# A change to a kernel

A Trainium2 kernel in raw Bass. Each change is traced through the code before it is run; then its result is given, and at the end why.

## The inputs

From the reference program:

~~~python
D_MODEL = 1024
BATCH = 1
SEQ = 512
DEPTH = 2
PLE_DIM = 256
A_HEADS = 8
A_HEAD_DIM = 64
IDX_HEADS = 4
IDX_DIM = 64
TOPK_MAX = 256
B_HEADS = 8
B_NOPE = 64
B_ROPE = 32
B_V = 64
Q_LORA = 384
KV_LORA = 256
C_CH = 512
CONV_W = 31
N_BRANCH = 3
BRANCH_W = 512
FF = (8 * D_MODEL + 3 * 256 - 1) // (3 * 256) * 256
ROPE_THETA = 10000.0
Q_BLOCK = 128
LN_EPS = 1e-5
RMS_EPS = 1e-6
ALPHA = (2 * DEPTH) ** 0.25
OUT_SCALE = (8 * DEPTH) ** -0.25
IN_SIZES = (A_HEADS * A_HEAD_DIM, A_HEAD_DIM, A_HEAD_DIM,
            IDX_HEADS * IDX_DIM, IDX_DIM, IDX_HEADS,
            Q_LORA, KV_LORA, B_ROPE,
            2 * C_CH,
            N_BRANCH * D_MODEL)
IN_SPLITS = tuple(int(v) for v in np.cumsum(IN_SIZES)[:-1])
N_IN = int(sum(IN_SIZES))
kernel_name = "hybrid_dsa_mla_conformer_deepnorm"
_drawn_inputs = setup_inputs
def setup_inputs(seed: int = 0) -> dict:
    key = jax.random.key(seed)
    ks = jax.random.split(key, 24)
    f32 = jnp.float32
    nrm = lambda k, shp, sc: jax.random.normal(k, shp, f32) * sc
    L, D = DEPTH, D_MODEL
    offset = jax.random.randint(ks[2], (BATCH, 1), 0, SEQ, dtype=jnp.int32)
    return {
        "x": nrm(ks[0], (BATCH, SEQ, D), 1.0),
        "p": nrm(ks[1], (DEPTH, BATCH, SEQ, PLE_DIM), 1.0),
        "positions": offset + jnp.arange(SEQ, dtype=jnp.int32)[None, :],
        "w_in": nrm(ks[3], (L, D, N_IN), D ** -0.5),
        "b_gate": nrm(ks[4], (L, N_BRANCH, D), 0.02),
        "q_norm_g": 1.0 + nrm(ks[5], (L, Q_LORA), 0.02),
        "w_uq": nrm(ks[6], (L, Q_LORA, B_HEADS * (B_NOPE + B_ROPE)), Q_LORA ** -0.5),
        "kv_norm_g": 1.0 + nrm(ks[7], (L, KV_LORA), 0.02),
        "w_ukv": nrm(ks[8], (L, KV_LORA, B_HEADS * (B_NOPE + B_V)), KV_LORA ** -0.5),
        "conv_w": nrm(ks[9], (L, CONV_W, C_CH), CONV_W ** -0.5),
        "conv_b": nrm(ks[10], (L, C_CH), 0.02),
        "conv_ln_g": 1.0 + nrm(ks[11], (L, C_CH), 0.02),
        "conv_ln_b": nrm(ks[12], (L, C_CH), 0.02),
        "w_branch": nrm(ks[13], (L, N_BRANCH, BRANCH_W, D), BRANCH_W ** -0.5 * OUT_SCALE),
        "w_out": nrm(ks[14], (L, D, D), D ** -0.5 * OUT_SCALE),
        "ln1_g": 1.0 + nrm(ks[15], (L, D), 0.02),
        "ln1_b": nrm(ks[16], (L, D), 0.02),
        "w_ffn_in": nrm(ks[17], (L, D, 2 * FF), D ** -0.5),
        "w_ffn_out": nrm(ks[18], (L, FF, D), FF ** -0.5 * OUT_SCALE),
        "w_ple_gate": nrm(ks[19], (L, D, D), D ** -0.5),
        "w_ple_proj": nrm(ks[20], (L, PLE_DIM, D), PLE_DIM ** -0.5 * OUT_SCALE),
        "ln2_g": 1.0 + nrm(ks[21], (L, D), 0.02),
        "ln2_b": nrm(ks[22], (L, D), 0.02),
    }
def setup_inputs(seed=0):
    import zlib
    import numpy as np
    out = dict(_drawn_inputs(seed))
    spreads = {}
    factors = {'b_gate': 8.0,
     'q_norm_g': 8.0,
     'w_uq': 3.286,
     'kv_norm_g': 8.0,
     'conv_b': 8.0,
     'conv_ln_g': 8.0,
     'conv_ln_b': 8.0}
    for name, (base, spread) in spreads.items():
        noise = np.random.default_rng([zlib.crc32(name.encode()), seed]).standard_normal(out[name].shape)
        drawn = base * np.exp(spread * noise) if base else spread * noise
        out[name] = __import__('jax').numpy.asarray(drawn.astype(out[name].dtype))
    for name, factor in factors.items():
        out[name] = (out[name] * factor).astype(out[name].dtype)
    return out
~~~

## The kernel

This version passes the check below. Parts that the changes do not touch are left out, as marked.

~~~python
from contextlib import ExitStack
import numpy as np
import concourse.bass as bass
from concourse import mybir
ALU = mybir.AluOpType
ACT = mybir.ActivationFunctionType
F32 = mybir.dt.float32
F32R = mybir.dt.float32r
I32 = mybir.dt.int32
P = 128
D = 1024
S = 512
L = 2
NT = S // P
DK = D // P
PLE = 256
AH, AD = 8, 64
IH, ID = 4, 64
TOPK = min(256, S // 4)
BH, BN, BR, BV = 8, 64, 32, 64
BQ = BN + BR
# ... lines 22 to 24 left out
FF = (8 * D + 3 * 256 - 1) // (3 * 256) * 256
# ... lines 26 to 28 left out
ALPHA = float((2 * L) ** 0.25)
# ... lines 30 to 42 left out
N_IN = C_GATE + 3 * D
# ... lines 44 to 47 left out
GROUP_K = {"idx": DK, "cq": DK, "ckv": DK, "qa": DK, "uq": QL // P, "ukv": KVL // P}
# ... lines 49 to 52 left out
T_GATE = T_U + 6 + 4
# ... lines 54 to 63 left out
TILES = T_FO + PARTS * DK
assert TILES % 4 == 0
TILE = 1024
LEAD = 3
WS = 4
STAT = (0, 6)
FILL, FILL_BANK = ((3, 0, 0), (6, 3, 9)), (7, 4)
# ... lines 71 to 77 stand in the diff
START = 1
PAR, _at = {}, 0
for _n, _c in (("bg", 3 * DK), ("cw", CK * CW), ("gq", 3), ("gkv", 2), ("cb", CK), ("clg", CK), ("clb", CK),
               ("l1g", DK), ("l1b", DK), ("l2g", DK), ("l2b", DK)):
    PAR[_n] = _at
    _at += _c
NPAR = _at
HALVED = PAR["gq"]
UNITS = 2 * AH * NT
# ... lines 87 to 93 left out
PT = 3 * P
Y_SPLIT = {57 + c: c for c in range(4)}
KA_SLOT = 8
SELECT_ROUNDS, SELECT_FRONT = TOPK // 8, 12
SELECT = [(k, part, qt) for k in range(SELECT_ROUNDS) for part in range(2) for qt in range(NT - 1, 0, -1)]
SELECT_LATE = SELECT[6 * SELECT_FRONT:]
LATE_SLOT = 2
KEEP_SLOT = LATE_SLOT + len(SELECT_LATE) // 2
# ... lines 102 to 118 left out
    steps = [("rope", 0), ("prep", ("B", 0)), ("prep keys", ("B", 0))]
# ... lines 120 to 167 left out
HALF = S // 2
# ... lines 169 to 235 left out
FRONT = [("tile", t) for t in range(T_CONV)] + [("scratch", n) for n in range(4)] + [("tile", T_CONV)]
FRONT += [("scratch", n) for n in range(4, SCRATCH_T)] + [("tile", T_CONV + 1)]
for _q, _after in enumerate(([("tile", T_CONV + 2)], [("first half", T_CONV + 3)], [("tile", T_CONV + 3)])):
    FRONT += [("scratch", SCRATCH_T + IH * _q + _h) for _h in range(IH)] + _after
FRONT += [("tile", t) for t in range(T_U, T_GATE)]
CONV_PLACE = {}
# ... lines 242 to 248 stand in the diff
VS_FI = VS_LN1 + V_LN1
V_FI = NR + NG + 3 * (NS - NG)
VS_LN2 = VS_FI + V_FI
V_LAYER = VS_LN2 + V_LN2
class Steps:
    def __init__(self, engine, semaphore):
# ... lines 255 to 257 left out
    def done(self, instruction):
        instruction.then_inc(self.semaphore, 1)
        self.n += 1
    def wait(self, back=0):
        self.engine.wait_ge(self.semaphore, self.base + (self.n - back))
    def end(self, name, n):
        assert self.n == n, f"{name} has {self.n} steps"
def build(nc, x_t, ple_t, pos, freq, weights, params, out):
    with ExitStack() as ctx:
# ... lines 267 to 269 left out
        def sem(name):
            return ctx.enter_context(nc.semaphore(name))
# ... lines 272 to 276 left out
        ident = sb("ident", 73728, [P, P])
        ones_d = sb("ones_d", 74240, [P, P])
# ... lines 279 to 346 left out
        sums = [sb("sums0", A0 + 34816, [P, 2, S]), sb("sums1", A0 + 106496, [P, 2, S])]
        sq = [sb("sq0", A0 + 55296, [P, 2, S]), sb("sq1", A0 + 110592, [P, 2, S])]
# ... lines 349 to 353 left out
        eps_ln = small[:, 24:25]
        warm = small[:, 25:26]
        mean4, var4, scale4 = small[:, 48:52], small[:, 52:56], small[:, 56:60]
# ... lines 357 to 361 left out
        psum = ctx.enter_context(nc.psum_tensor("banks", [P, 8, 512], F32))
# ... lines 363 to 389 left out
        conv_added, csq_added, yb_low = sem("conv_added"), sem("csq_added"), sem("yb_low")
        y_high, y_low, branch_out, merged, merged_high, merged_low = (
            sem("y_high"), sem("y_low"), sem("branch_out"), sem("merged"), sem("merged_high"), sem("merged_low"))
        u_ready, shift_sum, shift_ready, shifted, squared, sum_ready, sq_summed = (
            sem("u_ready"), sem("shift_sum"), sem("shift_ready"), sem("shifted"), sem("squared"), sem("sum_ready"),
            sem("sq_summed"))
        scaled, residual_ready = sem("scaled"), sem("residual_ready")
# ... lines 397 to 402 stand in the diff
            sem("mean_copied"), sem("scale_copied"), sem("centered_out"), sem("scaled_out"))
        p_high, p_low, pp_out, gated, h_done, ffn_th, ffn_s, ffn_high = (
            sem("p_high"), sem("p_low"), sem("pp_out"), sem("gated"), sem("h_done"), sem("ffn_th"), sem("ffn_s"),
            sem("ffn_high"))
        raw2_loaded = [sem("raw2_loaded0"), sem("raw2_loaded1")]
        x_raw = sem("x_raw")
# ... lines 409 to 445 left out
        block = ctx.enter_context(nc.Block())
        @block.sync
        def _(sp):
# ... lines 449 to 466 left out
            for layer in range(L):
# ... lines 468 to 481 left out
        @block.gpsimd
        def _(pool):
            nc.gpsimd.memset(ident[:], 0.0).then_inc(zeroed, 1)
            nc.gpsimd.memset(causal[:], 0.0).then_inc(zeroed, 1)
            nc.gpsimd.memset(ones_d[:], 1.0 / D).then_inc(consts_ready, 1)
            nc.gpsimd.memset(eps_ln, LN_EPS).then_inc(consts_ready, 1)
# ... lines 488 to 490 left out
            nc.gpsimd.affine_select(out=ident[:], in_=ident[:], compare_op=ALU.not_equal, fill=1.0, base=0,
# ... lines 492 to 494 left out
            def low(t, first):
                pool.wait_ge(hi_ready, first + (t + 1))
                nc.gpsimd.tensor_tensor(wl[:, t % WS, :], wraw[:, t % 2, :], wh[:, t % WS, :].bitcast(F32),
                                        ALU.subtract).then_inc(lo_ready, 1)
            pool.wait_ge(hi_ready, 1)
            nc.gpsimd.tensor_tensor(wl[:, 0, FIRST:TILE], wraw[:, 0, FIRST:TILE], wh[:, 0, FIRST:TILE].bitcast(F32),
                                    ALU.subtract).then_inc(lo_ready, 1)
# ... lines 502 to 518 left out
            def add_blocks(total, block, layer, j, ready, base, done):
# ... lines 520 to 522 left out
                nc.gpsimd.tensor_tensor(total[:], block(0) if j == 1 else total[:], block(j), ALU.add).then_inc(done, 1)
            for layer in range(L):
# ... lines 525 to 570 left out
                for _, (what, n) in FFN_POOL:
                    kind, j = FFN_UNITS[n]
                    pool.wait_ge(unit_high, layer * NU + (n + 1))
                    nc.gpsimd.tensor_tensor(ring(wl, n), raw_unit(kind, j), ring(wh, n).bitcast(F32),
                                            ALU.subtract).then_inc(a11_low if kind == "a11" else lo_ready, 1)
                tiles(layer, T_FO, TILES)
            pool.wait_ge(u_ready, L * 16 + 2)
            pool.wait_ge(mean_copied, 1)
            for j in POOL_OUT:
                nc.gpsimd.tensor_tensor(u[:, j], u[:, j], sq[1][:, 0], ALU.subtract).then_inc(centered_out, 1)
            pool.wait_ge(scale_copied, 1)
            for k, j in enumerate(POOL_OUT):
                pool.wait_ge(centered_out, k + 1)
                nc.gpsimd.tensor_tensor(u[:, j], u[:, j], sq[1][:, 1], ALU.mult).then_inc(scaled_out, 1)
# ... lines 585 to 596 left out
        @block.scalar
        def _(act):
# ... lines 599 to 604 left out
            nc.scalar.activation(warm, eps_ln, ACT.Copy).then_inc(warmed, 1)
            def high(t, first):
                act.wait_ge(tile_used, first + (max(t - WS + 1, 0) + START))
                act.wait_ge(raw_loaded[t % 2], 16 * (first // TILES * RAWS + raw_count(t)))
                nc.scalar.activation(wh[:, t % WS, :], wraw[:, t % 2, :], ACT.Copy).then_inc(hi_ready, 1)
            def gate(t, first, bank, dst, bias, done):
                act.wait_ge(tile_used, first + (t + 1 + START))
                nc.scalar.activation(dst, psum[:, bank, :], ACT.Tanh, scale=0.5, bias=bias).then_inc(done, 1)
            def attention(layer, first):
# ... lines 614 to 616 left out
                def rope_keys():
                    arrived("rope", 0)
                    bank = BANK_AT[("rope", 0, "")]
                    nc.scalar.activation(k_h[BN:BQ, 0, :], psum[BN:BQ, bank, :], ACT.Copy).then_inc(rope_high, 1)
                    nc.scalar.activation(k_h[BN:BQ, 1, :], psum[BN:BQ, bank, :], ACT.Copy).then_inc(turn_out, 1)
                def prepare(which):
# ... lines 623 to 628 left out
                    if mixer == "A":
                        nc.scalar.activation(q_h[0:AD, n % 2, :], psum[0:AD, bank, :], ACT.Copy)
                        nc.scalar.activation(q_l[AD:P, n % 2, :], psum[AD:P, bank, :], ACT.Copy).then_inc(turn_out, 1)
                    else:
                        nc.scalar.activation(q_h[0:BQ, n % 2, :], psum[0:BQ, bank, :], ACT.Copy).then_inc(turn_out, 1)
                def prepare_keys(which):
# ... lines 635 to 637 left out
                    nc.scalar.activation(k_h[0:BN, n % 2, :], psum[0:BN, bank, :], ACT.Copy).then_inc(turn_out, 1)
                    nc.scalar.activation(ukv_r[:, :, n * P:n * P + BN], ukv[:, :, n * P + BN:n * P + P],
                                         ACT.Copy).then_inc(v_high, 1)
                def exponentials(n):
                    w = width(n % NT)
                    act.wait_ge(masked, units + (n + 1))
                    nc.scalar.activation(pbuf[:, n % 3, 0:w], pbuf[:, n % 3, 0:w], ACT.Exp, scale=-1.0,
                                         bias=nmax[:, n % 4:n % 4 + 1],
                                         accum_out=psums[:, n % 8:n % 8 + 1]).then_inc(exp_ready, 1)
                def probabilities(n):
                    p = pbuf[:, n % 3, 0:width(n % NT)]
                    act.wait_ge(rinv_ready, units + (n + 1))
                    nc.scalar.activation(p, p, ACT.Copy, scale=rinv[:, n % 2:n % 2 + 1]).then_inc(prob_ready, 1)
                def turned_probabilities(n):
# ... lines 652 to 657 left out
                    nc.scalar.activation(dst, src, ACT.Copy).then_inc(turn_out, 1)
                def value_part(hd):
# ... lines 660 to 663 left out
                    nc.scalar.activation(low_part[own, :], psum[other, BANK_AT[("value", hd, "")], :],
                                         ACT.Copy).then_inc(part_out, 1)
                for kind, n in STEPS:
# ... lines 667 to 687 left out
                    if kind == "slot" and n == KA_SLOT:
                        nc.scalar.activation(ka_h[:], ka_t[:], ACT.Copy).then_inc(ka_high, 1)
                        nc.scalar.activation(idx_r[:, :, G_VA - AD:G_VA], h_idx[:, :, G_VA:G_VA + AD],
                                             ACT.Copy).then_inc(va_high, 1)
                    if kind == "slot" and n in Y_SPLIT:
# ... lines 693 to 696 left out
                        nc.scalar.activation(yh[1][:, c], yb[:, c], ACT.Copy).then_inc(y_high, 1)
            def squares(layer, n, j):
# ... lines 699 to 701 left out
                else:
                    act.wait_ge(u_ready, x0 + (j + 1 + 2))
                if j >= 3:
                    act.wait_ge(sq_summed, layer * 14 + (7 * n + (j - 2 if j <= IN_BANK else j - 1)))
                dst = sums[n][:, 1] if j == 0 else sq[n][:, j % 2] if j < IN_BANK else psum[:, 0, :]
                nc.scalar.activation(dst, u[:, j], ACT.Square).then_inc(squared, 1)
# ... lines 708 to 715 stand in the diff
                                     bias=column(("l1b", "l2b")[n], j)).then_inc(x_high, 1)
            def biased(layer, j):
                act.wait_ge(x_ready, layer * 16 + (DK + j + 1))
                nc.scalar.activation(u[:, j], u[:, j], ACT.Identity, bias=column("l1b", j)).then_inc(x_raw, 1)
            def input_high(j):
                act.wait_ge(x_loaded[j], 16)
                nc.scalar.activation(xh[:, j], u[:, j], ACT.Copy).then_inc(x_high, 1)
            act.wait_ge(raw_loaded[0], 16)
            nc.scalar.activation(wh[:, 0, 0:FIRST], wraw[:, 0, 0:FIRST], ACT.Copy).then_inc(first_high, 1)
            input_high(0)
            nc.scalar.activation(wh[:, 0, FIRST:TILE], wraw[:, 0, FIRST:TILE], ACT.Copy).then_inc(hi_ready, 1)
# ... lines 727 to 734 left out
            for layer in range(L):
                first = layer * TILES
                for kind, n in FRONT:
                    if kind == "first half":
                        continue
                    if kind == "tile":
# ... lines 741 to 752 left out
                        if n in tile_group:
                            g, k = tile_group[n]
                            name, ncol, _, tiles = TOKEN_GROUPS[g]
                            if k == tiles - 1:
                                act.wait_ge(tile_used, first + (n + 1 + START))
                                for b in range(NT):
                                    nc.scalar.activation(group_dst[name][:, b, col[g]:col[g] + ncol],
                                                         psum[:, 4 * (g % 2) + b, 0:ncol],
                                                         ACT.Copy).then_inc(group_out, 1)
# ... lines 762 to 766 left out
                        if n == 5:
                            act.wait_ge(roped_idx, layer * 2 + 2)
                            for w, c in ((0, G_KI), (1, G_KA)):
                                src = h_idx[:, :, c:c + AD].unsqueeze(2).to_broadcast([P, NT, 2, AD])
                                nc.scalar.activation(kdup[:, w].rearrange("p t (r d) -> p t r d", r=2), src,
                                                     ACT.Copy).then_inc(dup_ready, 1)
                        if n in (7, 9):
                            src, c, nn = (h_cq, QL, 0) if n == 7 else (h_ckv, KVL, NT)
                            for b in range(NT):
                                act.wait_ge(group_out, layer * OUTS + (8 if n == 7 else 12))
                                act.wait_ge(ssq_ready, layer * 8 + (nn + b + START))
                                nc.scalar.activation(relu[:, 0, 0:c], src[:, b, 0:c], ACT.Square,
                                                     accum_out=ssq[:, nn + b:nn + b + 1]).then_inc(ssq_ready, 1)
                        if n == 11:
                            act.wait_ge(var_rms, layer * 2 + 2)
                            nc.scalar.activation(rms, rms, ACT.Sqrt).then_inc(sd_rms, 1)
                    else:
                        bank = n % 4
                        act.wait_ge(scratch_ready, layer * SCRATCH + (n + 1))
                        if n < 4:
                            dst = (qi_t[:, 0], qi_t[:, 1], ki_t[:], ka_t[:])[n]
                            nc.scalar.activation(dst, psum[:, bank, :], ACT.Copy).then_inc(scratch_act, 1)
                        elif n < SCRATCH_T:
                            if n == 4:
                                act.wait_ge(par_loaded, layer * 16 + 16)
                            nc.scalar.activation(ch[:, n - 4], psum[:, bank, :], ACT.Copy,
                                                 scale=column("gq", n - 4)).then_inc(scratch_act, 1)
                        else:
# ... lines 795 to 797 left out
                            nc.scalar.activation(relu[:, k % 2, 0:w], psum[:, bank, 0:w], ACT.Relu,
                                                 scale=ID ** -0.5).then_inc(scratch_act, 1)
                attention(layer, first)
                act.wait_ge(value_out, layer * HEADS + HEADS)
                for c in range(4):
                    nc.scalar.activation(yh[0][:, c], ya[:, c], ACT.Copy).then_inc(y_high, 1)
                for j in range(CK):
                    act.wait_ge(centered_c, layer * CK + (j + 1))
                    nc.scalar.activation(csq[:, j], conv(j), ACT.Square).then_inc(squared_c, 1)
                def swish(j):
                    if j < CK:
# ... lines 809 to 811 left out
                        nc.scalar.activation(th_z[j % 2][:], conv(j), ACT.Tanh, scale=0.5).then_inc(th_ready, 1)
                    if j >= 1:
                        act.wait_ge(y2_ready, layer * CK + j)
                        nc.scalar.activation(yh[2][:, j - 1], conv(j - 1), ACT.Copy, scale=0.5).then_inc(y_high, 1)
                for q in range(12):
                    high(T_BR + q + LEAD, first)
                    if q == 1:
                        act.wait_ge(stat_ready, layer * 2 + 2)
                        nc.scalar.activation(rstd_c[:], psum[:, 1, :], ACT.Sqrt, scale=float(D // CC),
                                             bias=eps_ln).then_inc(sd_c, 1)
# ... lines 822 to 824 left out
                    if q >= 8:
                        for c in range(2):
                            n = 2 * (q - 8) + c
                            act.wait_ge(merged, layer * DK + (n + 1))
                            nc.scalar.activation(mh[:, n], gb[:, n], ACT.Copy, scale=0.5).then_inc(merged_high, 1)
                act.wait_ge(ple_loaded, layer * 16 + 16)
                act.wait_ge(tile_used, first + (T_OUT + START))
                nc.scalar.activation(ph[:], praw[:], ACT.Copy).then_inc(p_high, 1)
                def scale(j):
                    if j >= 4:
                        act.wait_ge(residual_ready, layer * DK + (j - 3))
                    nc.scalar.activation(psum[:, 4 + j % 4, :], xh[:, j].bitcast(F32), ACT.Copy,
                                         scale=ALPHA).then_inc(scaled, 1)
                act.wait_ge(branch_out, layer * 24 + 24)
                for j in range(4):
                    scale(j)
                for k in range(DK):
                    high(T_OUT + k + LEAD, first)
                    for j in {0: (4, 5), 2: (6, 7)}.get(k, ()):
                        scale(j)
                    for j in range(3) if k == 4 else (3, 4) if k == 5 else range(k - 1, k) if k > 5 else ():
                        squares(layer, 0, j)
                squares(layer, 0, DK - 1)
                deviation(layer, 0)
                high(T_PP + LEAD, first)
                def embedding_out(q):
                    act.wait_ge(tile_used, first + (T_PP + q + 1 + START))
                    for c in range(2):
                        nc.scalar.activation(pp[:, 2 * q + c], psum[:, 4 + 2 * (q % 2) + c, :], ACT.Copy,
                                             scale=0.5).then_inc(pp_out, 1)
# ... lines 855 to 864 left out
                def ffn(what, n):
                    at = layer * NS
                    used = layer * NU + 1
                    if what == "high":
# ... lines 869 to 883 left out
                        nc.scalar.activation(ring(wh, n), raw_unit(kind, j), ACT.Copy).then_inc(unit_high, 1)
# ... lines 885 to 889 left out
                    elif what == "t high":
                        act.wait_ge(t_made, layer * T_MADE[T4] + T_MADE[n])
                        nc.scalar.activation(t_hi[:, n], t_raw[:, n], ACT.Copy,
                                             scale=-1.0 if n in (T2, T4) else 1.0).then_inc(t_high, 1)
                    elif what == "gate":
                        gate(T_R + 2 * n, first, R_BANKS[n][0], th[:, n, :], 0.0, ffn_th)
                    elif what == "hidden high":
                        act.wait_ge(ffn_s, layer * NR + (n + 1))
                        nc.scalar.activation(hh[:, n, :], th[:, n, :], ACT.Copy, scale=0.5).then_inc(ffn_high, 1)
                    elif what == "m1":
# ... lines 900 to 902 left out
                        nc.scalar.activation(m1[:], psum[:, A_BANK[n % 2], 0:HALF], ACT.Copy).then_inc(m1_copied, 1)
                    elif what == "m7":
# ... lines 905 to 907 left out
                        nc.scalar.activation(m7[:], psum[:, E_BANK, 0:HALF], ACT.Copy).then_inc(m7_copied, 1)
                    elif what == "u2":
# ... lines 910 to 912 left out
                        nc.scalar.activation(u2[:], psum[:, A_BANK[n % 2], 0:HALF], ACT.Copy).then_inc(u2_copied, 1)
                    elif what == "th first" and n < NG:
                        act.wait_ge(c11_ready, at + (n + 1))
                        act.wait_ge(c21_ready, at + (n + 1))
                        nc.scalar.activation(psum[:, G_BANK, :], psum[:, G_BANK, :], ACT.Tanh,
                                             scale=0.5).then_inc(th_first, 1)
                    elif what == "th second" and n < NG:
                        act.wait_ge(c22_ready, at + (n + 1))
                        act.wait_ge(unit_used, used + UNIT_AT[("s4", n)])
                        nc.scalar.activation(psum[:, A_BANK[n % 2], :], psum[:, A_BANK[n % 2], :], ACT.Tanh,
                                             scale=0.5).then_inc(th_second, 1)
                    elif what == "th first":
# ... lines 925 to 927 left out
                        nc.scalar.activation(th_half[0], psum[:, G_BANK, 0:HALF], ACT.Tanh,
                                             scale=0.5).then_inc(th_first, 1)
                    elif what == "high first":
# ... lines 931 to 934 left out
                        nc.scalar.activation(hh[:, n - NG + NR, 0:HALF], psum[:, G_BANK, 0:HALF], ACT.Copy,
                                             scale=-0.5).then_inc(high_first, 1)
                    elif what == "th second":
                        act.wait_ge(unit_used, used + UNIT_AT[("s4", n)])
                        nc.scalar.activation(th_half[1], psum[:, A_BANK[n % 2], 0:HALF], ACT.Tanh,
                                             scale=0.5).then_inc(th_second, 1)
                    elif what == "high second":
                        act.wait_ge(product_second, at + (n + 1))
                        nc.scalar.activation(hh[:, n - NG + NR, HALF:S], psum[:, A_BANK[n % 2], 0:HALF], ACT.Copy,
                                             scale=-0.5).then_inc(high_second, 1)
                def high_tile(t):
                    act.wait_ge(raw_loaded[t % 2], 16 * (layer * RAWS + raw_count(t)))
                    nc.scalar.activation(wh[:, t % WS, :], wraw[:, t % 2, :], ACT.Copy).then_inc(hi_ready, 1)
# ... lines 948 to 950 left out
                for k in range(PARTS * DK):
                    if k == 0:
                        ffn("tile", LEAD)
                    elif T_FO + k + LEAD < TILES or layer < L - 1:
                        high(T_FO + k + LEAD, first)
                    for j in SQUARES_AT.get(k, ()):
                        squares(layer, 1, j)
                squares(layer, 1, DK - 1)
                deviation(layer, 1)
                if layer < L - 1:
                    high(LEAD, first + TILES)
                    for j in range(DK):
# ... lines 963 to 971 stand in the diff
                            ins = nc.scalar.activation(u[:, j], u[:, j], ACT.Identity, scale=column("l2g", j),
                                                       bias=column("l2b", j))
                        else:
                            act.wait_ge(z_ready, layer * 16 + (DK + j + 1))
                            ins = nc.scalar.activation(u[:, j], u[:, j], ACT.Identity, bias=column("l2b", j))
                        ins.then_inc(z_full, 1)
        @block.tensor
        def _(pe):
# ... lines 980 to 985 left out
            def project(t, first, src_h, src_l, nk, outs, ready=None, ks=None, waits=True):
# ... lines 987 to 992 left out
                for c, bank in enumerate(outs):
                    for k in ks:
                        if ready is not None and c == 0:
                            ready(k)
                        last = three(psum[:, bank, :], h[:, k, c * P:c * P + P], lw[:, k, c * P:c * P + P],
                                     src_h[:, k], src_l[:, k], k == 0, k == nk - 1)
                if ks[-1] == nk - 1:
                    last.then_inc(tile_used, 1)
            def group(t, layer, first):
# ... lines 1002 to 1018 left out
                for kk in range(min(nk, GROUP_K[name] - nk * part)):
# ... lines 1020 to 1024 left out
                    for b in range(NT):
# ... lines 1026 to 1029 left out
                        last = nc.tensor.matmul(o, tl_, h[:, kk], start=False, stop=(k == GROUP_K[name] - 1))
                last.then_inc(tile_used, 1)
            def scratch(n, layer):
# ... lines 1033 to 1043 left out
                if n < SCRATCH_T:
                    for b in range(NT):
# ... lines 1046 to 1053 left out
                        last = nc.tensor.transpose(psum[:, n % 4, b * P:b * P + P], src, ident[:])
                else:
                    qt, h = logit(n)
                    rows = slice(ID * (h % 2), ID * (h % 2) + ID)
                    last = nc.tensor.matmul(psum[:, n % 4, 0:width(qt)], qi_t[rows, h // 2, qt * P:qt * P + P],
                                            ki_t[rows, 0:width(qt)], start=True, stop=True)
                last.then_inc(scratch_ready, 1)
            def attention(layer, first):
# ... lines 1062 to 1073 left out
                def turn_blocks(kind, n, part, blocks, rows):
                    bank = bank_for(kind, n, part)
                    for b, src in enumerate(blocks):
                        last = nc.tensor.transpose(psum[0:rows, bank, b * P:b * P + P], src, ident[:])
                    last.then_inc(turned, 1)
# ... lines 1079 to 1106 left out
                def value(hd):
# ... lines 1108 to 1118 left out
                    for i, (b, pt) in enumerate(passes):
                        v = ukv_r[:, b, hd * P:hd * P + P] if hd < BH else idx_r[:, b, G_VA - AD:G_VA + AD]
                        last = nc.tensor.matmul(psum[:, bank, P * b:S], v, pt[:, (PT + P) * b:PT * b + S],
                                                start=(i == 0), stop=(i == len(passes) - 1))
                    last.then_inc(value_ready, 1)
                pe.wait_ge(roped_u, layer * 2 + 2)
                for kind, n in STEPS:
                    if kind == "part":
# ... lines 1127 to 1132 left out
                        last = three(psum[:, 6 + t % 2, :], wh[:, (T_GATE + t) % WS, c], wl[:, (T_GATE + t) % WS, c],
                                     xh[:, k], xl[:, k], k == 0, k == DK - 1)
                        if k == DK - 1:
                            last.then_inc(tile_used, 1)
# ... lines 1137 to 1152 left out
            def down(t, part, first, bank, start, stop):
                arrived(t, first)
                blocks = min(DK, FK - part * DK)
                for b in range(blocks):
                    k, c = part * DK + b, slice(b * P, b * P + P)
                    last = three(psum[:, bank, :], wh[:, t % WS, c], wl[:, t % WS, c], hh[:, k], hl[:, k],
                                 start and b == 0, stop and b == blocks - 1)
                last.then_inc(tile_used, 1)
            def shift(layer, n):
                pe.wait_ge(shift_sum, layer * 2 + (n + 1))
                nc.tensor.matmul(psum[:, 0, :], ones_d[:], sums[n][:, 0], start=True, stop=True).then_inc(shift_ready, 1)
            def fill(n, bank):
# ... lines 1165 to 1189 stand in the diff
                if c == 0:
                    arrived(T_PP + q, first)
                    if q == 0:
                        pe.wait_ge(p_low, layer + 1)
                    if q >= 2:
                        pe.wait_ge(pp_out, layer * DK + 2 * (q - 1))
                h = wh[:, q % WS, 0:4 * P].rearrange("p (k n) -> p k n", k=2)
                lw = wl[:, q % WS, 0:4 * P].rearrange("p (k n) -> p k n", k=2)
                for k in range(2):
                    last = three(psum[:, 4 + 2 * (q % 2) + c, :], h[:, k, c * P:c * P + P], lw[:, k, c * P:c * P + P],
                                 ph[:, k], pl[:, k], k == 0, k == 1)
                if c == 1:
                    last.then_inc(tile_used, 1)
# ... lines 1203 to 1205 left out
            for _ in range(14):
                nc.tensor.matmul(psum[:, 7, 0:P], ones_d[:], ident[:], start=True, stop=True)
            pe.sem_inc(passed, 1)
            for layer in range(L):
# ... lines 1210 to 1230 left out
                nc.tensor.matmul(psum[:, 0, :], ones_d[:], conv_sum[:], start=True, stop=True).then_inc(stat_ready, 1)
                for q in range(12):
# ... lines 1233 to 1237 left out
                    if q == 2:
                        pe.wait_ge(csq_added, layer * (CK - 1) + (CK - 1))
                        nc.tensor.matmul(psum[:, 1, :], ones_d[:], csq_sum[:], start=True,
# ... lines 1241 to 1250 left out
                def side_by_side(t, bank, src_h, src_l, ready):
                    for c in range(2):
                        arrived(t + c, first)
                    for kk in range(DK):
                        ready(kk)
                        cols = slice(kk * P, kk * P + P)
                        for c in range(2):
                            last = three(psum[:, bank + c, :], wh[:, (t + c) % WS, cols], wl[:, (t + c) % WS, cols],
                                         src_h[:, kk], src_l[:, kk], kk == 0, kk == DK - 1)
                            if kk == DK - 1:
                                last.then_inc(tile_used, 1)
# ... lines 1262 to 1283 left out
                def unit(i):
# ... lines 1285 to 1321 left out
                    for k in range(KH):
# ... lines 1323 to 1327 left out
                        last = three(psum[:, bank, 0:HALF], ring(wh, i)[:, c], ring(wl, i)[:, c], tok_h, tok_l,
# ... lines 1329 to 1346 left out
        def _(dve):
# ... lines 1348 to 1421 left out
            def attention(layer, last_conv_input):
                units, turns = layer * UNITS, layer * TURNS
                acc = psum[:, 5, :]
                def mask(n):
                    qt = n % NT
                    w = width(qt)
                    bias = causal[:, S - w:S] if n < UNITS // 2 or qt == 0 else keep_bias[:, wide(qt):wide(qt) + w]
                    scale = BQ ** -0.5 if n < UNITS // 2 else AD ** -0.5
# ... lines 1430 to 1458 left out
                def tap(j, k):
# ... lines 1460 to 1468 left out
                    else:
                        steps.wait(back=0)
# ... lines 1471 to 1474 left out
                def lows(kind, which):
                    if kind == "rope":
                        bank = BANK_AT[("rope", 0, "")]
                        dve.wait_ge(turn_out, turns + (TURN_AT[("rope", 0, "")] + 1))
                        for b in range(2):
                            ins = v.tensor_tensor(k_l[BN:BQ, b, :], psum[BN:BQ, bank, :],
                                                  k_h[BN:BQ, b, :].bitcast(F32), ALU.subtract)
# ... lines 1482 to 1487 left out
                    if mixer == "A":
                        v.tensor_tensor(q_h[AD:P, n % 2, :], psum[0:AD, bank, :], q_h[0:AD, n % 2, :].bitcast(F32),
                                        ALU.subtract)
                        v.tensor_tensor(q_l[0:AD, n % 2, :], psum[AD:P, bank, :], q_l[AD:P, n % 2, :].bitcast(F32),
                                        ALU.subtract).then_inc(qk_low, 1)
                        return
                    rows, hi, lo = (BQ, q_h, q_l) if part == "q" else (BN, k_h, k_l)
                    v.tensor_tensor(lo[0:rows, n % 2, :], psum[0:rows, bank, :], hi[0:rows, n % 2, :].bitcast(F32),
                                    ALU.subtract).then_inc(qk_low, 1)
                    if part == "k" and n == 0:
                        dve.wait_ge(v_high, layer * BH + 1)
                        v.tensor_tensor(ukv_r[:, :, BN:P], ukv[:, :, BN:P], ukv_r[:, :, 0:BN].bitcast(F32),
                                        ALU.subtract).then_inc(v_first, 1)
# ... lines 1501 to 1506 left out
                steps.wait()
                for slot in range(UNITS + NORM_LAG):
# ... lines 1509 to 1514 left out
                    late = SELECT_LATE[k:k + 2] if k >= 0 else []
# ... lines 1516 to 1531 left out
                steps.end("V_ATTN", V_ATTN)
            def norm(layer, n, start, tile):
                x0, g, b = layer * 16 + 8 * n, ("l1g", "l2g")[n], ("l1b", "l2b")[n]
                last = n == 1 and layer == L - 1
                total, squares = sums[n][:, 0], sums[n][:, 1]
# ... lines 1537 to 1541 left out
                def add_square(j):
# ... lines 1543 to 1545 left out
                    block = sq[n][:, j % 2] if j < IN_BANK else psum[:, 0, :]
                    v.tensor_tensor(squares, squares, block, ALU.add).then_inc(sq_summed, 1)
                start(0)
                start(1)
                for j in range(4):
                    arrive(j)
                    if j == 1:
                        dve.wait_ge(u_ready, x0 + (2 + 2))
                        v.tensor_tensor(total, u[:, 0], u[:, 1], ALU.add).then_inc(shift_sum, 1)
# ... lines 1555 to 1568 left out
                steps.done(v.scalar_tensor_tensor(in_bank, psum[:, 0, :], -8.0, total, ALU.mult, ALU.add))
                dve.wait_ge(shifted, layer * 8 + (4 * n + 4))
                for j in range(2, DK):
# ... lines 1572 to 1575 left out
                    steps.wait()
                    if j < DK - 1:
                        steps.done(v.tensor_tensor(in_bank, in_bank, u[:, j], ALU.add))
                    else:
                        v.tensor_tensor(total, total, psum[:, 2 + j % 2, :], ALU.add).then_inc(sum_ready, 1)
                    if j == DK - 2:
                        steps.wait()
# ... lines 1583 to 1611 stand in the diff
                    if j < mine:
                        if last and j == 1:
                            dve.wait_ge(scale_copied, 1)
                        if j >= EARLY:
                            steps.wait(back=min(EARLY - 1, mine - 1 - j))
                        v.scalar_tensor_tensor(u[:, j], u[:, j], column(g, j), scale, ALU.mult,
                                               ALU.mult).then_inc(z_ready, 1)
                        if j + EARLY < mine:
                            center(j + EARLY)
                    i = j - (n == 0)
                    if 0 <= i < DK and not last:
                        dve.wait_ge(x_high, x0 + (DK + i + 1))
                        v.scalar_tensor_tensor(xl[:, i], u[:, i], column(b, i), xh[:, i].bitcast(F32), ALU.add,
                                               ALU.subtract).then_inc(x_ready, 1)
            dve.sem_inc(passed, 1)
            for layer in range(L):
# ... lines 1628 to 1639 left out
                rope(h_cq[:, :, QL:QL + BR].unsqueeze(2), 1, BR // 2, AD // 2, key_rope.unsqueeze(2), roped_u,
# ... lines 1641 to 1645 left out
                steps.done(v.reciprocal(rms, rms))
                steps.wait()
# ... lines 1648 to 1658 left out
                def c_lows(n):
                    dve.wait_ge(scratch_act, layer * SCRATCH + (n + 1))
                    v.scalar_tensor_tensor(cl[:, n - 4], psum[:, n % 4, :], column("gq", n - 4),
                                           ch[:, n - 4].bitcast(F32), ALU.mult, ALU.subtract).then_inc(c_low, 1)
# ... lines 1663 to 1691 left out
                steps.wait()
# ... lines 1693 to 1702 left out
                steps.wait()
                steps.end("V_FRONT", V_FRONT)
# ... lines 1705 to 1709 left out
                for j in range(CK):
                    v.scalar_tensor_tensor(conv(j), psum[:, 0, :], -float(D // CC), conv(j), ALU.mult,
                                       ALU.add).then_inc(centered_c, 1)
                for c in range(4):
                    dve.wait_ge(y_high, layer * 12 + (5 + c))
                    v.tensor_tensor(yl[0][:, c], ya[:, c], yh[0][:, c].bitcast(F32), ALU.subtract).then_inc(y_low, 1)
                def branch(q):
# ... lines 1717 to 1733 left out
                    if br == 2:
                        for c in range(2):
                            n = 2 * pair + c
                            dve.wait_ge(merged_high, layer * DK + (n + 1))
                            v.scalar_tensor_tensor(ml[:, n], gb[:, n], 0.5, mh[:, n].bitcast(F32), ALU.mult,
                                                   ALU.subtract).then_inc(merged_low, 1)
                def standardise(j):
                    steps.done(v.tensor_tensor(conv(j), conv(j), rstd_c[:], ALU.mult))
                    steps.wait()
# ... lines 1743 to 2007 left out
~~~

## The check

Each version is built for the chip and then run in the instruction-level simulator with its race detector on. The run must end, and the outputs must be finite and agree with the reference within bounds. A version can fail by a data race, a semaphore race, a deadlock, NaN or inf, wrong values, a read of memory that it has not written, or a refusal by the build. The simulator fills memory that was never written with NaN and refuses most reads of bytes that still belong to an earlier tile.

## Change 1, to the kernel above

~~~diff
--- before.py
+++ after.py
@@ -71,7 +71,7 @@
 FIRST = 452
 POOL_OUT = (7, 6)
 OUT_ORDER = (0, 1, 7, 2, 6, 3, 4, 5)
-EARLY = 2
+EARLY = 1
 SQUARES_AT = {4 * PARTS + 1: (0, 1), 4 * PARTS + 2: (2,), 5 * PARTS: (3, 4), 6 * PARTS: (5,), 7 * PARTS: (6,)}
 IN_BANK = 5
 TOTAL_BANK = (6, 5)
@@ -242,7 +242,7 @@
 for _j in range(CK):
     for _v in range(2):
         CONV_PLACE[(T_CONV if _j < 2 else T_U + 2) + 2 * _j + _v] = (_j, _v)
-V_FRONT, V_ATTN, V_CONV, V_LN1, V_LN2 = 127 - len(SELECT_LATE), 109 + len(SELECT_LATE), 5, 22, 22
+V_FRONT, V_ATTN, V_CONV, V_LN1, V_LN2 = 127 - len(SELECT_LATE), 109 + len(SELECT_LATE), 5, 19, 19
 VS_ATTN = V_FRONT
 VS_CONV = VS_ATTN + V_ATTN
 VS_LN1 = VS_CONV + V_CONV
@@ -397,6 +397,7 @@
         mean_ready, sq_ready, var_ready, warmed, sd_ready, diag_ready, spread, mean_spread = (
             sem("mean_ready"), sem("sq_ready"), sem("var_ready"), sem("warmed"), sem("sd_ready"), sem("diag_ready"),
             sem("spread"), sem("mean_spread"))
+        mean_squared = sem("mean_squared")
         z_ready, x_high, x_ready, z_full = (
             sem("z_ready"), sem("x_high"), sem("x_ready"), sem("z_full"))
         mean_copied, scale_copied, centered_out, scaled_out = (
@@ -708,8 +709,10 @@
             def deviation(layer, n):
                 act.wait_ge(warmed, layer * 2 + (n + 1 + START))
                 nc.scalar.activation(warm, eps_ln, ACT.Sqrt).then_inc(warmed, 1)
+                act.wait_ge(mean_spread, layer * 2 + (n + 1))
+                nc.scalar.activation(sums[n][:, 0], psum[:, STAT[n] + 1, :], ACT.Square).then_inc(mean_squared, 1)
                 act.wait_ge(var_ready, layer * 2 + (n + 1))
-                nc.scalar.activation(var4, var4, ACT.Sqrt, bias=eps_ln).then_inc(sd_ready, 1)
+                nc.scalar.activation(sums[n][:, 1], sums[n][:, 1], ACT.Sqrt, bias=eps_ln).then_inc(sd_ready, 1)
             def norm_high(layer, n, j):
                 act.wait_ge(z_ready, layer * 16 + (8 * n + j + 1))
                 nc.scalar.activation(xh[:, j], u[:, j], ACT.Identity,
@@ -963,9 +966,9 @@
                         norm_high(layer, 1, j)
                 else:
                     act.wait_ge(mean_spread, layer * 2 + 2)
-                    nc.scalar.activation(sq[1][:, 0], psum[:, STAT[1], :], ACT.Copy).then_inc(mean_copied, 1)
+                    nc.scalar.activation(sq[1][:, 0], psum[:, STAT[1] + 1, :], ACT.Copy).then_inc(mean_copied, 1)
                     act.wait_ge(z_ready, layer * 16 + (DK + 1))
-                    nc.scalar.activation(sq[1][:, 1], psum[:, STAT[1] + 1, :], ACT.Copy).then_inc(scale_copied, 1)
+                    nc.scalar.activation(sq[1][:, 1], psum[:, STAT[1], :], ACT.Copy).then_inc(scale_copied, 1)
                     for j in OUT_ORDER:
                         if j in POOL_OUT:
                             act.wait_ge(scaled_out, POOL_OUT.index(j) + 1)
@@ -1165,25 +1168,17 @@
                 for _ in range(n):
                     nc.tensor.matmul(psum[:, bank, 0:P], ones_d[:], ident[:], start=True, stop=True)
             def norm(layer, n, before=None, between=None):
-                mean, scale, by_mean, by_square = [psum[:, b, :] for b in (STAT[n], STAT[n] + 1, STAT[n] + 1, 2)]
-                def by_token(bank, block):
-                    for b in range(NT):
-                        last = nc.tensor.matmul(bank[:, b:b + 1], block[:, b * P:b * P + P], ones_d[:, 0:1], start=True,
-                                                stop=True)
-                    return last
+                mean, mean_square = psum[:, STAT[n] + 1, :], psum[:, STAT[n], :]
                 if before is not None:
                     before()
                 fill(FILL[n][0], FILL_BANK[n])
                 pe.wait_ge(sum_ready, layer * 2 + (n + 1))
-                by_token(by_mean, sums[n][:, 0]).then_inc(mean_ready, 1)
+                nc.tensor.matmul(mean, ones_d[:], sums[n][:, 0], start=True, stop=True).then_inc(mean_spread, 1)
                 pe.wait_ge(sq_summed, layer * 14 + 7 * (n + 1))
-                by_token(by_square, sums[n][:, 1]).then_inc(sq_ready, 1)
-                nc.tensor.matmul(mean, ones_d[:], sums[n][:, 0], start=True, stop=True).then_inc(mean_spread, 1)
+                nc.tensor.matmul(mean_square, ones_d[:], sums[n][:, 1], start=True, stop=True).then_inc(sq_ready, 1)
                 if between is not None:
                     between()
                 fill(FILL[n][1], FILL_BANK[n])
-                pe.wait_ge(diag_ready, layer * 2 + (n + 1))
-                nc.tensor.matmul(scale, ones_d[:], sums[n][:, 1], start=True, stop=True).then_inc(spread, 1)
                 if layer < L - 1 or n == 0:
                     fill(FILL[n][2], FILL_BANK[n])
             def embedding(q, c, layer, first):
@@ -1583,29 +1578,19 @@
                         steps.done(v.tensor_tensor(total, in_bank, u[:, DK - 1], ALU.add))
                     for k in {4: (1, 2, 3), 5: (4,), 6: (5, 6), 7: (7,)}.get(j, ()):
                         add_square(k)
-                mean, scale, by_mean, by_square = [psum[:, b, :] for b in (STAT[n], STAT[n] + 1, STAT[n] + 1, 2)]
+                mean, scale = psum[:, STAT[n] + 1, :], psum[:, STAT[n], :]
                 def center(j):
                     steps.done(v.tensor_tensor(u[:, j], u[:, j], mean, ALU.subtract))
-                dve.wait_ge(mean_ready, layer * 2 + (n + 1))
-                steps.done(v.tensor_copy(mean4, by_mean[:, 0:NT]))
-                steps.wait()
-                steps.done(v.tensor_tensor(scale4, mean4, mean4, ALU.mult))
-                steps.wait()
-                dve.wait_ge(sq_ready, layer * 2 + (n + 1))
-                v.tensor_tensor(var4, by_square[:, 0:NT], scale4, ALU.subtract).then_inc(var_ready, 1)
-                dve.wait_ge(sd_ready, layer * 2 + (n + 1))
-                steps.done(v.reciprocal(scale4, var4))
-                steps.wait()
-                v.scalar_tensor_tensor(squares.rearrange("p (t x) -> p t x", t=NT),
-                                       ident[:].unsqueeze(1).to_broadcast([P, NT, P]), float(D),
-                                       scale4.unsqueeze(2).to_broadcast([P, NT, P]), ALU.mult,
-                                       ALU.mult).then_inc(diag_ready, 1)
                 dve.wait_ge(mean_spread, layer * 2 + (n + 1))
                 mine = DK - len(POOL_OUT) if last else DK
                 if last:
                     dve.wait_ge(mean_copied, 1)
-                for j in range(EARLY):
-                    center(j)
+                dve.wait_ge(sq_ready, layer * 2 + (n + 1))
+                dve.wait_ge(mean_squared, layer * 2 + (n + 1))
+                v.tensor_tensor(squares, scale, total, ALU.subtract).then_inc(var_ready, 1)
+                center(0)
+                dve.wait_ge(sd_ready, layer * 2 + (n + 1))
+                v.reciprocal(scale, squares).then_inc(spread, 1)
                 steps.wait()
                 dve.wait_ge(spread, layer * 2 + (n + 1))
                 for j in range(DK + 1):
~~~

### Trace

1. Hunks in order.
 - `EARLY` goes from 2 to 1: the number of blocks centred ahead in the vector engine's `norm`.
 - `V_LN1, V_LN2` go from 22 to 19: counts of the `steps` semaphore.
 - New semaphore `mean_squared`.
 - `deviation`: a new ACT Square reads bank `STAT[n] + 1` and writes `sums[n][:, 0]`. The Sqrt moves from `var4` to `sums[n][:, 1]`.
 - Last-layer copies: the mean now comes from bank 7 and the scale from bank 6.
 - PE `norm`: by-token matmuls, the `diag_ready` wait and the scale matmul go. The mean goes to bank `STAT[n] + 1` and the mean square to bank `STAT[n]`.
 - DVE `norm`: `mean4/scale4/var4` and the diagonal go. A full-width variance, an early `center(0)` and a reciprocal into PSUM come in. `if last: dve.wait_ge(mean_copied, 1)` now stands before the variance.

2. `EARLY` and the counts. The removed `steps.done` calls are the copy into `mean4`, the multiply into `scale4` and the reciprocal, three in all, and 22 - 3 = 19. The number of `center` calls does not depend on `EARLY`: before, 2 + 6 for `mine` = 8; after, 1 + 7. For the last norm it is 2 + 4 before and 1 + 5 after. The counts move by exactly three.

3. Does `back=min(EARLY - 1, mine - 1 - j)` still order each scaling after its centring? Now `back` is 0 for every j >= 1. For j = 0 the plain `steps.wait()` after the reciprocal covers `center(0)`. For j = 1, `center(1)` is issued after scaling 0 and the wait covers all counted steps. At j = 7, `center(7)` was issued in trip 6. Each `u[:, j]` is waited for, and the suspicion closes on `steps.wait(back=...)`.

4. Mean matmul, n = 0. PE waits `sum_ready` and writes bank 1, where `by_mean` stood at the same point before. It increments `mean_spread`. For n = 1 the bank is 7, again the old `by_mean` bank. `fill` uses `FILL_BANK` 7 for n = 0 and 4 for n = 1, so ACT's read of bank 1 or 7 does not meet the fills.

5. Mean-square matmul, n = 0, bank 0. ACT writes squares j = 5 to 7 into `psum[:, 0, :]` and DVE adds them with `sq_summed`. PE waits `sq_summed >= layer * 14 + 7`, so all seven additions are complete before bank 0 is written. For n = 1 it waits 14 and writes bank 6. Nothing is open here.

6. ACT Square overwrites `sums[n][:, 0]`, which the mean matmul reads. The wait `mean_spread >= layer * 2 + (n + 1)` is met by that matmul's own completion, so the overwrite follows the read. DVE then reads `total` after `mean_squared`. ACT reads bank 1 and DVE's `center(0)` also reads bank 1. The Trainium skill's PSUM page makes even read against read in one bank a collision, but `dve.wait_ge(mean_squared, ...)` precedes `center(0)`, which keeps them apart.

7. Operands. `v.tensor_tensor(squares, scale, total, ALU.subtract)` has one PSUM input (`scale`) and one SBUF input (`total`), inside the limit of one PSUM tensor input for VectorE. `v.reciprocal(scale, squares)` writes fp32 to PSUM, a 4-byte dtype. ACT's Sqrt with `bias=eps_ln` is in place in SBUF. All are allowed.

8. Values. `ones_d` holds 1/D, so bank `STAT[n] + 1` holds the mean on every partition and bank `STAT[n]` the mean square. The difference is the variance, then sqrt(var + eps), then the reciprocal. The former factor `float(D)` compensated for `ones_d` in the diagonal product, and that matmul is gone. Finite and consistent.

9. Ordering of `squares`: the PE read ends with `sq_ready`, waited for by DVE before writing it. ACT's Sqrt waits `var_ready`, and DVE's reciprocal waits `sd_ready`. The reciprocal's output is waited for through `spread`. Ordered throughout.

10. The moved `mean_copied` wait: can it be met in the last norm (layer 1, n = 1)? DVE's order is now:
 - wait `mean_spread >= 4`
 - `if last: dve.wait_ge(mean_copied, 1)`
 - wait `sq_ready >= 4`, wait `mean_squared >= 4`
 - variance subtraction, `.then_inc(var_ready, 1)`.

 ACT's order at that place is `squares(layer, 1, DK - 1)`, then `deviation(layer, 1)`, and only then the `else` branch with `nc.scalar.activation(sq[1][:, 0], psum[:, STAT[1] + 1, :], ACT.Copy).then_inc(mean_copied, 1)`.

11. Values by hand. In layer 1, `deviation(1, 1)` waits `mean_spread >= 4` (met), runs the Square and makes `mean_squared` 4. It then waits `var_ready >= 4`. So far `var_ready` has three increments: layer 0 n = 0 and n = 1, layer 1 n = 0. The fourth is DVE's variance, behind `mean_copied >= 1`. `mean_copied` is 0, because its copy is later in ACT's own stream than the `var_ready` wait. ACT waits for DVE and DVE waits for ACT.

12. Could another increment break the cycle? The only printed increment of `mean_copied` is that copy. The gpsimd block only waits for it, `pool.wait_ge(mean_copied, 1)`. Another increment before the copy would have voided its purpose of ordering DVE and GpSimd after ACT's copy. `var_ready` has one printed increment per norm. In the old code the `mean_copied` wait stood after `sd_ready` and the diagonal, so ACT had already left `deviation` and the copy could run. The move creates the cycle.

13. Earlier norms: for (0,0), (0,1) and (1,0) `last` is false and the wait is absent. Thus `mean_spread`, `mean_squared`, `var_ready`, `sd_ready` and `spread` proceed in a line without a loop.

14. Scale copy: ACT reads bank 6 after `z_ready >= 1 * 16 + 9`, that is scaling 0 of the last norm, and DVE waits `scale_copied` before scaling 1. `center(1)` meanwhile reads bank 7. This is clean but is never reached.

15. Later PE reuse of banks 0 and 1 after the first norm: the FFN's bank choices and waits are left out. The scale now stays in bank 0 to the last scaling, while before it was the mean. No printed line shows an access that meets it. Aliases of `sums[0]` are likewise left out.

16. Weighing. The cycle of steps 10 to 12 is certain on every schedule: DVE at `mean_copied >= 1`, ACT at `var_ready >= 4`, with GpSimd and the output behind them. The bank-0 lifetime in step 15 is only a possibility resting on lines left out. The forecast is a hang in the last layer's second norm.

Verdict before the run: it deadlocks (chance of passing: 2 in 100).

### Result

The version deadlocked.

~~~text
DeadlockException: Deadlock detected!
simulate(): machine quiescent with 18 timeline(s) still parked — deadlock:
  core 0 I-1378: parked on SemWait { wait: SyncWait { sync_type: semaphore, id: 204, ant_name: Some("mean_copied"), wait_mode: sem_ge_imm, wait_value: Some(1), wait_reg: None }, receive_overhead_ns: 35 }
  core 0 I-23402: parked on SemWait { wait: SyncWait { sync_type: semaphore, id: 204, ant_name: Some("mean_copied"), wait_mode: sem_ge_imm, wait_value: Some(1), wait_reg: None }, receive_overhead_ns: 11 }
  core 0 I-23434: parked on SemWait { wait: SyncWait { sync_type: semaphore, id: 97, ant_name: Some("barrier_Pool_Activation_PE_DVE_SP_release"), wait_mode: sem_ge_imm, wait_value: Some(1), wait_reg: None }, receive_overhead_ns: 12 }
  core 0 I-533: parked on SemWait { wait: SyncWait { sync_type: semaphore, id: 203, ant_name: Some("z_full"), wait_mode: sem_ge_imm, wait_value: Some(1), wait_reg: None }, receive_overhead_ns: 0 }
  core 0 I-5712: parked on SemWait { wait: SyncWait { sync_type: semaphore, id: 193, ant_name: Some("var_ready"), wait_mode: sem_ge_imm, wait_value: Some(4), wait_reg: None }, receive_overhead_ns: 8 }
[cut]
~~~

## Trying a fix

Steps 10 to 12 found this cycle: I-5712 is parked on `var_ready` >= 4 and I-1378 and I-23402 on `mean_copied` >= 1. The repair must signal the variance before that wait, yet keep the wait ahead of `center(0)`, which reads bank 7. The message is cut.

~~~diff
--- before.py
+++ after.py
@@ -1584,9 +1584,9 @@
                 dve.wait_ge(mean_spread, layer * 2 + (n + 1))
                 mine = DK - len(POOL_OUT) if last else DK
-                if last:
-                    dve.wait_ge(mean_copied, 1)
                 dve.wait_ge(sq_ready, layer * 2 + (n + 1))
                 dve.wait_ge(mean_squared, layer * 2 + (n + 1))
                 v.tensor_tensor(squares, scale, total, ALU.subtract).then_inc(var_ready, 1)
+                if last:
+                    dve.wait_ge(mean_copied, 1)
                 center(0)
                 dve.wait_ge(sd_ready, layer * 2 + (n + 1))
~~~

The variance now raises `var_ready` to 4, so ACT leaves `deviation`, copies the mean and raises `mean_copied` before `center(0)` reads bank 7. During that copy the variance touches only bank 6 in PSUM. No count changes. The hang may have hidden a race in what comes after it in the last norm. That is the main risk. Chance of passing: 70 in 100.

The patched version passed the check.

The pass confirms that the order is free of the cycle and that no fault stood hidden behind it in the simulator; the patched version was not run on a chip. The patch cures the fault. One clause of the forecast, "During that copy the variance touches only bank 6", is wrong: ACT copies after `var_ready`, so the variance is over. In the last norm `center(0)` can no longer overlap ACT's Sqrt. The wait could also follow `sd_ready`, with `center(0)` behind it. The sentence "The repair must signal the variance before that wait" was too strict: moving ACT's mean copy ahead of its `var_ready` wait would break the cycle too.

## Why change 1 failed

The rule comes from the code: each engine's waits run in stream order, so a signal issued behind a wait cannot release that wait. In the kernel before the change the awaited copy was already behind `deviation` in ACT's stream, but DVE's wait for it stood after the variance and the `sd_ready` wait, so ACT could leave `deviation` and copy. A chip would hang too (not run): the Trainium skill's page on debugging hangs gives unsatisfiable semaphore waits as a usual cause.

The trace in hindsight. Steps 10 and 11 decided it and hold. Step 12 leaned partly on intent ("would have voided its purpose"), and the waits parked on `mean_copied` at value 1 settle that no increment came. Step 15 rested on left-out lines. The patched version keeps the scale in bank 0 and ran clean in the simulator, so no such fault showed there; the chip was not run.

To carry over. When a change moves a wait earlier past an increment on one engine, check where the awaited signal is issued in the other engine's stream, and whether that engine must first wait, directly or through other engines, for the increment now held back; include branches taken only in the last layer.
